# Late modulation work spread across the attention heads, an on-chip broadcast for the first decay rows, and new weight slots around the output projection

A Trainium2 kernel in Tile, reviewed for correctness before it was run.

## The reference

~~~python
import math
import jax, jax.numpy as jnp
from jax import lax
import numpy as np
D_MODEL = 1024
BATCH = 1
SEQ = 512
DEPTH = 1
GRID_W = 64
CTX_LEN = 256
POOL_GROUPS = 4
POOL_WINDOWS = (2, 4, 8, 16)
POOL_WIDTH = D_MODEL
POOL_GROUP_DIM = POOL_WIDTH // POOL_GROUPS
M_HEADS = 4
M_HEAD_DIM = D_MODEL // M_HEADS
M_WIDTH = M_HEADS * M_HEAD_DIM
CONV_W = 3
CHUNK = 128
D_FF = -(-8 * D_MODEL // (3 * 256)) * 256
N_GATE_COLS = 4 * M_HEADS
IN_COLS = POOL_WIDTH + 4 * M_WIDTH + 2 * D_MODEL + N_GATE_COLS
EPS = 1e-6
kernel_name = "hybrid_pool_mlstm_dit_prefix"
def _rmsnorm(x, gain):
    xf = x.astype(jnp.float32)
    y = xf * lax.rsqrt(jnp.mean(xf * xf, axis=-1, keepdims=True) + EPS)
    return y.astype(x.dtype) * gain
def _modulate(x, gain, shift, scale):
    return _rmsnorm(x, gain) * (1 + scale) + shift
def _swiglu(h, w_in, w_out):
    g, u = jnp.split(h @ w_in, 2, axis=-1)
    return (jax.nn.silu(g) * u) @ w_out
def _window_sum(x, w, axis):
    n = x.shape[axis]
    cs = jnp.cumsum(x, axis=axis)
    zero = jnp.zeros_like(lax.slice_in_dim(cs, 0, 1, axis=axis))
    cs = jnp.concatenate([zero, cs], axis=axis)
    t = jnp.arange(n)
    lo = jnp.clip(t - w // 2, 0, n)
    hi = jnp.clip(t + w // 2, 0, n)
    s = jnp.take(cs, hi, axis=axis) - jnp.take(cs, lo, axis=axis)
    return s, (hi - lo).astype(x.dtype)
def _pool_mixer(u, w_pool, scale, on_grid):
    B, N, _ = u.shape
    G = POOL_GROUP_DIM
    uf = u.astype(jnp.float32)
    outs = []
    for g, w in enumerate(POOL_WINDOWS):
        ug = uf[..., g * G:(g + 1) * G]
        if on_grid:
            rows = N // GRID_W
            ug2 = ug.reshape(B, rows, GRID_W, G)
            s_r, cnt_r = _window_sum(ug2, w, 1)
            s_rc, cnt_c = _window_sum(s_r, w, 2)
            mean = (s_rc / (cnt_r[:, None] * cnt_c[None, :])[None, :, :, None]).reshape(B, N, G)
        else:
            s, cnt = _window_sum(ug, w, 1)
            mean = s / cnt[None, :, None]
        outs.append(jnp.einsum('bnc,cd->bnd', (mean - ug).astype(u.dtype), w_pool[g]))
    return jnp.concatenate(outs, axis=-1) * scale
def _short_conv(x, w, b):
    n = x.shape[1]
    pad = CONV_W // 2
    xp = jnp.pad(x, ((0, 0), (pad, pad), (0, 0)))
    y = b
    for j in range(CONV_W):
        y = y + xp[:, j:j + n] * w[j]
    return y
def _to_heads(a):
    B, N, _ = a.shape
    return a.reshape(B, N, M_HEADS, M_HEAD_DIM).transpose(0, 2, 1, 3).astype(jnp.float32)
def _flip_t(a):
    return jnp.flip(a, axis=2)
def _mlstm_prepare(q, k, v, gates_pre, conv_w, conv_b, b_gates):
    qk = jax.nn.silu(_short_conv(jnp.concatenate([q, k], axis=-1), conv_w, conv_b))
    q, k = jnp.split(qk, 2, axis=-1)
    g = (gates_pre + b_gates).astype(jnp.float32).transpose(0, 2, 1)
    i_f, f_f, i_b, f_b = jnp.split(g, 4, axis=1)
    return _to_heads(q) * M_HEAD_DIM ** -0.5, _to_heads(k), _to_heads(v), (i_f, f_f, i_b, f_b)
def _mlstm_scan(q, k, v, i_pre, f_pre, state):
    B, H, N, dk = q.shape
    dv = v.shape[-1]
    L = CHUNK
    nc = N // L
    logf = jax.nn.log_sigmoid(f_pre)
    def to_chunks(a):
        return jnp.moveaxis(a.reshape(B, H, nc, L, *a.shape[3:]), 2, 0)
    mask = jnp.tril(jnp.ones((L, L), dtype=bool))
    def step(carry, inp):
        C0, n0, m0 = carry
        qc, kc, vc, ic, fc = inp
        b = jnp.cumsum(fc, axis=-1)
        a = b + m0[..., None]
        Dm = jnp.where(mask, b[..., :, None] - b[..., None, :] + ic[..., None, :], -jnp.inf)
        m = jnp.maximum(a, jnp.max(Dm, axis=-1))
        S = jnp.einsum('bhtd,bhsd->bhts', qc, kc) * jnp.exp(Dm - m[..., None])
        sa = jnp.exp(a - m)
        num = jnp.einsum('bhts,bhsv->bhtv', S, vc) + sa[..., None] * jnp.einsum('bhtd,bhdv->bhtv', qc, C0)
        den = jnp.sum(S, axis=-1) + sa * jnp.einsum('bhtd,bhd->bht', qc, n0)
        h = num / jnp.maximum(jnp.abs(den), jnp.exp(-m))[..., None]
        bL = b[..., -1]
        w = bL[..., None] - b + ic
        m_new = jnp.maximum(bL + m0, jnp.max(w, axis=-1))
        ws = jnp.exp(w - m_new[..., None])
        s0 = jnp.exp(bL + m0 - m_new)
        C_new = s0[..., None, None] * C0 + jnp.einsum('bhsd,bhsv->bhdv', kc * ws[..., None], vc)
        n_new = s0[..., None] * n0 + jnp.einsum('bhs,bhsd->bhd', ws, kc)
        return (C_new, n_new, m_new), h
    state, hs = lax.scan(step, state, (to_chunks(q), to_chunks(k), to_chunks(v), to_chunks(i_pre), to_chunks(logf)))
    h = jnp.moveaxis(hs, 0, 2).reshape(B, H, N, dv)
    return h, state
def _mlstm_bidir(q, k, v, gates, state_f, state_b):
    i_f, f_f, i_b, f_b = gates
    h_f, st_f = _mlstm_scan(q, k, v, i_f, f_f, state_f)
    h_b, st_b = _mlstm_scan(_flip_t(q), _flip_t(k), _flip_t(v), _flip_t(i_b), _flip_t(f_b), state_b)
    return h_f + _flip_t(h_b), st_f, st_b
def _mlstm_readout(h, o, gain):
    B, H, N, dh = h.shape
    h = h.transpose(0, 2, 1, 3)
    h = h * lax.rsqrt(jnp.mean(h * h, axis=-1, keepdims=True) + EPS)
    h = h.reshape(B, N, H * dh).astype(o.dtype) * gain
    return h * jax.nn.sigmoid(o)
def _token_mixer(a_lat, a_ctx, w_in, b_gates, conv_w, conv_b, w_pool, pool_scale, mh_gain, w_out, with_ctx_out):
    split_at = np.cumsum([POOL_WIDTH, M_WIDTH, M_WIDTH, M_WIDTH, M_WIDTH, D_MODEL, D_MODEL]).tolist()
    p_lat = jnp.split(a_lat @ w_in, split_at, axis=-1)
    p_ctx = jnp.split(a_ctx @ w_in, split_at, axis=-1)
    qc, kc, vc, gc = _mlstm_prepare(p_ctx[1], p_ctx[2], p_ctx[3], p_ctx[7], conv_w, conv_b, b_gates)
    ql, kl, vl, gl = _mlstm_prepare(p_lat[1], p_lat[2], p_lat[3], p_lat[7], conv_w, conv_b, b_gates)
    B = a_ctx.shape[0]
    state0 = (jnp.zeros((B, M_HEADS, M_HEAD_DIM, M_HEAD_DIM), jnp.float32),
              jnp.zeros((B, M_HEADS, M_HEAD_DIM), jnp.float32),
              jnp.zeros((B, M_HEADS), jnp.float32))
    h_ctx, st_f, st_b = _mlstm_bidir(qc, kc, vc, gc, state0, state0)
    h_lat, _, _ = _mlstm_bidir(ql, kl, vl, gl, st_f, st_b)
    def merge(p, h, on_grid):
        pool_out = _pool_mixer(p[0], w_pool, pool_scale, on_grid)
        m_out = _mlstm_readout(h, p[4], mh_gain)
        y = jax.nn.sigmoid(p[5]) * pool_out + jax.nn.sigmoid(p[6]) * m_out
        return y @ w_out
    mix_lat = merge(p_lat, h_lat, True)
    mix_ctx = merge(p_ctx, h_ctx, False) if with_ctx_out else None
    return mix_lat, mix_ctx
def setup_inputs(seed: int = 0) -> dict:
    key = jax.random.key(seed)
    ks = jax.random.split(key, 24)
    def nrm(k, shape, scale):
        return jax.random.normal(k, shape, jnp.float32) * scale
    G = POOL_GROUP_DIM
    gi = nrm(ks[11], (DEPTH, 2, M_HEADS), 0.1)
    gf = jnp.linspace(3.0, 6.0, M_HEADS, dtype=jnp.float32) + nrm(ks[12], (DEPTH, 2, M_HEADS), 0.1)
    b_gates = jnp.stack([gi, gf], axis=2).reshape(DEPTH, N_GATE_COLS)
    return {
        "x": nrm(ks[0], (BATCH, SEQ, D_MODEL), 1.0),
        "c": nrm(ks[1], (BATCH, D_MODEL), 1.0),
        "ctx": nrm(ks[2], (BATCH, CTX_LEN, D_MODEL), 1.0),
        "c_ctx": nrm(ks[3], (D_MODEL,), 1.0),
        "norm_mix": 1.0 + nrm(ks[4], (DEPTH, D_MODEL), 0.02),
        "norm_ffn": 1.0 + nrm(ks[5], (DEPTH, D_MODEL), 0.02),
        "norm_final": 1.0 + nrm(ks[6], (D_MODEL,), 0.02),
        "w_ada": nrm(ks[7], (DEPTH, D_MODEL, 6 * D_MODEL), 0.5 * D_MODEL ** -0.5),
        "b_ada": nrm(ks[8], (DEPTH, 6 * D_MODEL), 0.01),
        "w_in": nrm(ks[9], (DEPTH, D_MODEL, IN_COLS), D_MODEL ** -0.5),
        "b_gates": b_gates,
        "conv_w": nrm(ks[13], (DEPTH, CONV_W, 2 * M_WIDTH), CONV_W ** -0.5),
        "conv_b": nrm(ks[14], (DEPTH, 2 * M_WIDTH), 0.01),
        "w_pool": nrm(ks[15], (DEPTH, POOL_GROUPS, G, G), G ** -0.5),
        "pool_scale": 1.0 + nrm(ks[16], (DEPTH, POOL_WIDTH), 0.1),
        "mh_gain": 1.0 + nrm(ks[17], (DEPTH, M_WIDTH), 0.02),
        "w_out": nrm(ks[18], (DEPTH, D_MODEL, D_MODEL), D_MODEL ** -0.5),
        "w_ffn_in": nrm(ks[19], (DEPTH, D_MODEL, 2 * D_FF), D_MODEL ** -0.5),
        "w_ffn_out": nrm(ks[20], (DEPTH, D_FF, D_MODEL), D_FF ** -0.5),
    }
def reference(x, c, ctx, c_ctx, norm_mix, norm_ffn, norm_final, w_ada, b_ada, w_in, b_gates, conv_w, conv_b,
              w_pool, pool_scale, mh_gain, w_out, w_ffn_in, w_ffn_out):
    xc = ctx
    for l in range(DEPTH):
        last = l == DEPTH - 1
        mod = jax.nn.silu(c) @ w_ada[l] + b_ada[l]
        mod_c = jax.nn.silu(c_ctx) @ w_ada[l] + b_ada[l]
        sh1, sc1, g1, sh2, sc2, g2 = jnp.split(mod[:, None, :], 6, axis=-1)
        csh1, csc1, cg1, csh2, csc2, cg2 = jnp.split(mod_c, 6)
        a_lat = _modulate(x, norm_mix[l], sh1, sc1)
        a_ctx = _modulate(xc, norm_mix[l], csh1, csc1)
        mix_lat, mix_ctx = _token_mixer(a_lat, a_ctx, w_in[l], b_gates[l], conv_w[l], conv_b[l], w_pool[l],
                                        pool_scale[l], mh_gain[l], w_out[l], not last)
        x = x + g1 * mix_lat
        x = x + g2 * _swiglu(_modulate(x, norm_ffn[l], sh2, sc2), w_ffn_in[l], w_ffn_out[l])
        if not last:
            xc = xc + cg1 * mix_ctx
            xc = xc + cg2 * _swiglu(_modulate(xc, norm_ffn[l], csh2, csc2), w_ffn_in[l], w_ffn_out[l])
    return _rmsnorm(x, norm_final)
_drawn_inputs = setup_inputs
def setup_inputs(seed=0):
    import zlib
    import numpy as np
    out = dict(_drawn_inputs(seed))
    spreads = {}
    factors = {'ctx': 4.666,
     'norm_mix': 8.0,
     'norm_ffn': 8.0,
     'norm_final': 7.788,
     'b_ada': 5.3,
     'conv_w': 12.936,
     'conv_b': 64.0,
     'pool_scale': 3.336,
     'mh_gain': 64.0,
     'c_ctx': 4.465}
    for name, (base, spread) in spreads.items():
        noise = np.random.default_rng([zlib.crc32(name.encode()), seed]).standard_normal(out[name].shape)
        drawn = base * np.exp(spread * noise) if base else spread * noise
        out[name] = __import__('jax').numpy.asarray(drawn.astype(out[name].dtype))
    for name, factor in factors.items():
        out[name] = (out[name] * factor).astype(out[name].dtype)
    return out
~~~

## The kernel before

This version passed the check below.

Parts that the change does not touch are left out, as marked.

~~~python
import math
from contextlib import ExitStack
import numpy as np
import concourse.bass as bass
import concourse.tile as tile
from concourse import mybir
from concourse._compat import with_exitstack
F32 = mybir.dt.float32
F32R = mybir.dt.float32r
AF = mybir.ActivationFunctionType
ALU = mybir.AluOpType
PSUM = bass.MemoryType.PSUM
DRAM = bass.MemoryType.DRAM
P = 128
D = 1024
KT = D // P
T = 512
TC = 256
NTOK = (T + TC) // P
H = 4
DH = 256
DFF = 2816
FT = DFF // P
EPS = 1e-6
NEG = -1.0e30
NG = 16
BUFS = {"a": 24, "tmp": 7, "kq": 7, "q": 4, "E": 6, "Sp": 10, "m": 7, "pm": 4, "act": 16, "x1": 8, "oh": 5, "ol": 5}
LINE = 256
NEXT = 48
WMAX = KT // 2 * (DH + NG)
PBW = 15 * 71
FIRST = (24, 40, 25, 41, 8, 9)
C_NM, C_NF, C_NFIN = 0, 8, 16
C_CW, C_CB = 24, 72
C_PS, C_MG, C_C, C_CC, C_BA = 88, 96, 104, 112, 120
NPAR = 168
U0, Q0, K0, O0, G5, G6 = 0, 8, 16, 24, 32, 40
WARM = (27, 2, 0, 1, 0)
NOSYNC = mybir.DependencyInfo(mybir.DependencyClass.NoSync, mybir.DependencyReason.DATA)
@with_exitstack
def layer_kernel(ctx: ExitStack, tc, xT, cT, w0, w1, wv0, wv, wada_a, wada_b, par, crow, bg, wpool,
                 wout, wffi, wffo, icnt, consts, out):
    nc = tc.nc
    V = nc.vector
    cnt = [0]
    pools, homes, stacks = {}, {}, {}
    def open_pool(name, tags, side="left"):
        st = ExitStack()
        p = st.enter_context(tc.tile_pool(name=name, bufs=1, side=side, reuse_waits="tile"))
# ... lines 50 to 55 left out
    def tl(tag, shape, dtype=F32, bufs=1, align=None):
        cnt[0] += 1
        return homes[tag].tile(shape, dtype, name=f"{tag}_{cnt[0]}", tag=tag, bufs=bufs, align_bytes=align)
    def S(tag, dtype=F32):
        return tl(tag, [P, T], dtype, BUFS[tag], LINE)
    ps = ctx.enter_context(tc.tile_pool(name="ps", bufs=4, space=PSUM))
    dram = ctx.enter_context(tc.tile_pool(name="dram", bufs=1, space=DRAM))
    def PS(tag="ps"):
        cnt[0] += 1
        return ps.tile([P, 512], F32, name=f"{tag}{cnt[0]}", tag=tag, bufs=4)
    open_pool("main", ("wr", "wh", "wl", "tmp", "small", "rc", "rc2"))
    open_pool("ap", ("a",), "right")
    open_pool("mix", ("m", "pm", "pa", "pb"), "right")
    open_pool("kqp", ("kq", "q"))
    open_pool("st", ("x", "cx", "ada", "row"))
    def small(shape, nm, dtype=F32, home="small"):
        return homes[home].tile(shape, dtype, name=nm, tag=nm, bufs=1)
# ... lines 73 to 76 left out
    parm = small([P, NPAR], "parm")
    nc.sync.dma_start(parm, par)
    def pcol(base, j):
        return parm[:, base + j:base + j + 1]
# ... lines 81 to 110 left out
    keep_warm(WARM[0], warm)
    def wide(tag, bufs=2):
        return tl(tag, [P, D], F32R, bufs, LINE)
    def wload(src, n, dst=None, skip=0):
        raw = tl("wr", [P, WMAX], F32, 3)
        nc.sync.dma_start(raw[:, :n], src)
# ... lines 117 to 135 left out
    def split(src, h, l):
        nc.scalar.copy(h, src)
        V.tensor_sub(l, src, h.bitcast(F32))
        return h, l
    def tsplit(src, tag):
        return split(src, S(tag, F32R), S(tag, F32R))
    def mm3(dst, wparts, aparts, first=True, last=True, on=False):
        n = len(wparts)
        for i, ((wh, wl), (ah, al)) in enumerate(zip(wparts, aparts)):
# ... lines 145 to 188 left out
    ALL = slice(0, T)
    HALF = (slice(0, T // 2), slice(T // 2, T))
# ... lines 191 to 199 left out
    def mod_rows(k):
# ... lines 201 to 209 left out
        return rows
    def mod_cols(k, rows):
        bank = PS()
        for w in range(2):
# ... lines 214 to 250 left out
    def stage(k, r):
# ... lines 252 to 257 left out
        w_first.append([(wh[:, i * P:(i + 1) * P], wl[:, i * P:(i + 1) * P]) for i in range(len(FIRST))])
    def products(k, lo, hi, parts=((0, 0), (0, 1), (1, 0))):
        for i in range(lo, hi):
            for w, x in parts:
# ... lines 262 to 299 left out
    wv_first += vload(wv0, DH + NG, 1)
    acc0 = dict(zip(FIRST, acc0))
    def conv_part(acc, n, j, dsts=None):
        y = S("tmp")
        nc.scalar.activation(y[:, :n], acc[:, :n], AF.Identity, bias=pcol(C_CB, j), scale=pcol(C_CW, 16 + j))
        V.scalar_tensor_tensor(y[:, 1:n], acc[:, 0:n - 1], pcol(C_CW, j), y[:, 1:n], ALU.mult, ALU.add)
        V.scalar_tensor_tensor(y[:, 0:n - 1], acc[:, 1:n], pcol(C_CW, 32 + j), y[:, 0:n - 1], ALU.mult, ALU.add)
        s = S("tmp")
        tanh_half(s[:, :n], y[:, :n])
        gated(y[:, :n], s[:, :n], y[:, :n])
        return split(y[:, :n], *dsts) if dsts else tsplit(y, "kq")
    def lat_tile(idx):
        if idx in acc0:
            return acc0[idx]
        acc = PS()
        mm3(acc, wload(w1[idx], D)[0], aT)
        return acc
    def crow_setup():
        t = tl("pb", [P, PBW], F32, 2)
        nc.sync.dma_start(crow_s, crow.broadcast_to([P, D]))
        tanh_half(t[:, :D], crow_s)
        gated(crow_s, t[:, :D], crow_s)
    def queries(h):
        return [conv_part(lat_tile(Q0 + 2 * h + dk), T, 2 * h + dk,
                          [tl("q", [P, T + NEXT], F32R, BUFS["q"], LINE)[:, NEXT:] for _ in range(2)]) for dk in range(2)]
    def keys(h):
        ks = []
        kch, kcl = S("kq", F32R), S("kq", F32R)
        for dk in range(2):
            w = wload(w1[K0 + 2 * h + dk], D, None if h else "Sp")[0]
            acc, acc2 = PS(), PS()
            mm3(acc[:, :TC], w, acT)
            mm3(acc2, w, aT)
            o = dk * TC
            ch, cl = conv_part(acc, TC, KT + 2 * h + dk, (kch[:, o:o + TC], kcl[:, o:o + TC]))
            lh, ll = conv_part(acc2, T, KT + 2 * h + dk)
            ks.append([(a[:, i * P:(i + 1) * P], b[:, i * P:(i + 1) * P])
                       for a, b, m in ((ch, cl, 2), (lh, ll, 4)) for i in range(m)])
        return ks
    def pooled(j):
# ... lines 340 to 351 left out
        A = view(tl("pa", [P, PBW]), n, wid)
        nc.gpsimd.memset(A, 0.0)
        nc.scalar.copy(A[:, rl:rl + R, lw:lw + W0], u3)
        steps = [1] + [2 ** (i + 1) for i in range({2: 0, 4: 1, 8: 2, 16: 3}[w])]
        cur = A
        if w <= 8:
            for st in steps:
                B = pb(n - st, wid)
                V.tensor_add(B, cur[:, 0:n - st, :], cur[:, st:n, :])
                cur, n = B, n - st
        else:
            while n > 1:
                B = pb(n // 2, wid)
                V.tensor_add(B, cur[:, 0:n // 2, :], cur[:, n // 2:n, :])
                cur, n = B, n // 2
        cw = wid
        for st in steps:
            B = pb(n, cw - st)
            V.tensor_add(B, cur[:, :, 0:cw - st], cur[:, :, st:cw])
            cur, cw = B, cw - st
        ic = S("tmp")
        nc.sync.dma_start(ic, icnt[j // 2:j // 2 + 1, :].broadcast_to([P, T]))
        mean = S("tmp")
        m3 = mean.rearrange("p (r c) -> p r c", r=R)
        i3 = ic.rearrange("p (r c) -> p r c", r=R)
        V.tensor_mul(m3, cur if n == R else cur.broadcast_to([P, R, W0]), i3)
        V.tensor_sub(m3, m3, A[:, rl:rl + R, lw:lw + W0])
        return tsplit(mean, "pm")
    def pool_mix(g, pp):
        parts, _, _ = wload(wpool[g], 2 * DH)
        ys = []
        for e in range(2):
            acc = PS()
            mm3(acc, [parts[2 * i + e] for i in range(2)], pp)
            y1 = S("tmp")
            nc.scalar.activation(y1, acc, AF.Copy, scale=half_ps[:, 2 * g + e:2 * g + e + 1])
            ys.append(y1)
        return ys
    def tanh_tile(idx, tag):
        s = S(tag)
        tanh_half(s, lat_tile(idx))
        return s
    def mgate(j):
        s = tanh_tile(O0 + j, "m")
        V.tensor_scalar(s, s, 1.0, None, ALU.add)
        mgs[j] = s
        yield
        gated(s, tanh_tile(G6 + j, "tmp"), s)
        yield
    mgs = [None] * KT
    def mgate_all(j):
        for _ in mgate(j):
            pass
    def late_mod(lo, hi):
        for i in range(lo, hi):
            wa = tl("pb", [P, PBW], F32, 2)
            nc.sync.dma_start(wa[:, :D], wada_b[i])
            V.scalar_tensor_tensor(wa[:, :D], wa[:, :D], 0.5, crow_s, ALU.mult, ALU.mult,
                                   accum_out=mods[:, i:i + 1])
    crow_s = small([P, D], "crow_s", home="pa")
    close_pool("st")
    open_pool("att", ("vh", "vl", "Sp", "E", "gate"))
    maskF, maskB = (small([P, P], n, home="gate") for n in ("maskF", "maskB"))
    for i, t in ((2, maskF), (3, maskB)):
        nc.sync.dma_start(t, consts[:, i * P:(i + 1) * P])
    cst = S("tmp")
    nc.sync.dma_start(cst, consts[:, 4 * P:8 * P])
    triU, triL, sel127, sel0 = (cst[:, i * P:(i + 1) * P] for i in range(4))
    def atok(i):
        src = acT if i < 2 else aT
        i -= 0 if i < 2 else 2
        return [(h[:, i * P:(i + 1) * P], l[:, i * P:(i + 1) * P]) for h, l in src]
    bgt = small([P, NG], "bgt", home="gate")
    nc.sync.dma_start(bgt, bg.broadcast_to([P, NG]))
    gif = small([P, 2, 2, 6, H], "gif", home="gate")
    def values(h, wp=None):
        n = DH + NG if h == 0 else DH
        if wp is None:
            wp = vload(wv[h - 1], n, 0) + vload(wv[h - 1], n, 1)
        vh = tl("vh", [P, NTOK, DH + 2], F32R)
        vl = tl("vl", [P, NTOK, DH + 2], F32R)
        nc.gpsimd.memset(vh[:, :, DH:DH + 1].bitcast(F32), 1.0)
        nc.gpsimd.memset(vh[:, :, DH + 1:DH + 2].bitcast(F32), 0.0)
        nc.gpsimd.memset(vl[:, :, DH:DH + 2].bitcast(F32), 0.0)
        accs = {}
        for i, half in ((2, 0), (3, 0), (4, 0), (2, 1), (3, 1), (4, 1), (5, 0), (5, 1), (0, 0), (0, 1), (1, 0), (1, 1)):
            if half == 0:
                accs[i] = PS()
            acc = accs[i]
            for kk in range(4 * half, 4 * half + 4):
                (wh, wl), (ah, al) = wp[kk], atok(i)[kk]
                nc.tensor.matmul(acc[:, :n], ah, wh, start=kk == 0, stop=False)
                nc.tensor.matmul(acc[:, :n], ah, wl, start=False, stop=False)
                nc.tensor.matmul(acc[:, :n], al, wh, start=False, stop=kk == KT - 1)
            if half == 0:
                continue
            if h == 0:
                gsrc = acc[:, DH:DH + NG].rearrange("p (d c h) -> p d c h", d=2, c=2)
                bsrc = bgt.rearrange("p (d c h) -> p d c h", d=2, c=2)
                for d, j in ((0, i), (1, 1 - i if i < 2 else 7 - i)):
                    V.tensor_add(gif[:, :, d, j, :], gsrc[:, d], bsrc[:, d])
            nc.scalar.copy(vh[:, i, :DH], acc[:, :DH])
            V.tensor_sub(vl[:, i, :DH], acc[:, :DH], vh[:, i, :DH].bitcast(F32))
        return vh, vl
    NGC = 2 * 6 * H
    def gates():
        def E(nm, shape=(P, 2, 6, H)):
            return small(list(shape), nm, home="gate")
        def flat(t):
            return t.rearrange("p d j h -> p (d j h)")
        gi, gf = flat(gif[:, 0]), flat(gif[:, 1])
        free = [E(n) for n in ("g_ab", "g_u", "g_w", "g_w2", "g_pl")]
        ab, u, w, w2, pl = (flat(t) for t in free)
        lf = E("g_lf", (P, NGC))
        V.scalar_tensor_tensor(ab, gf, -1.0, gf, ALU.mult, ALU.max)
        nc.scalar.activation(u, ab, AF.Exp, scale=-1.0)
        V.tensor_scalar(w, u, 2.0, None, ALU.add)
        V.reciprocal(w, w)
# ... lines 470 to 474 left out
        V.scalar_tensor_tensor(pl, pl, 1.0, w, ALU.add, ALU.mult)
        V.tensor_scalar(lf, gf, 0.0, None, ALU.min)
        V.scalar_tensor_tensor(lf, pl, -2.0, lf, ALU.mult, ALU.add)
        yield
        hn = NGC // 2
        acc = PS("pat")
        nc.tensor.matmul(acc[:, 0:hn], triU, lf[:, 0:hn], start=True, stop=True)
        nc.tensor.matmul(acc[:, hn:NGC], triL, lf[:, hn:NGC], start=True, stop=True)
        b = E("g_b")
        V.tensor_copy(flat(b), acc[:, :NGC])
        acc = PS("pat")
        nc.tensor.matmul(acc[:, :NGC], ones, lf, start=True, stop=True)
        bL = E("g_bL")
        V.tensor_copy(flat(bL), acc[:, :NGC])
        g = E("g_g")
        V.tensor_sub(flat(g), gi, flat(b))
        Ml = E("g_Ml")
        rowmax = S("tmp")
        for d in range(2):
            acc = PS("pat")
            nc.tensor.transpose(acc[:hn, :P], g[:, d].rearrange("p j h -> p (j h)"), ident)
            row = rowmax[:hn, 2 * d * P:(2 * d + 1) * P]
            V.tensor_copy(row, acc[:hn, :P])
            mr = rowmax[:hn, (2 * d + 1) * P:(2 * d + 2) * P]
            a_, b_ = (row, mr) if d == 0 else (row[:, ::-1], mr[:, ::-1])
            V.tensor_tensor_scan(b_, a_, a_, NEG, ALU.max, ALU.max)
            acc = PS("pat")
            nc.tensor.transpose(acc[:, :hn], mr, ident[:hn, :hn])
            V.tensor_copy(Ml[:, d].rearrange("p j h -> p (j h)"), acc[:, :hn])
        acc = PS("pat")
        for d, sel in ((0, sel127), (1, sel0)):
            nc.tensor.matmul(acc[:, d * hn:(d + 1) * hn], sel, Ml[:, d].rearrange("p j h -> p (j h)"),
                             start=True, stop=True)
        MLb = free[0]
        V.tensor_copy(flat(MLb), acc[:, :NGC])
        m0 = E("g_m0")
        V.memset(m0[:, :, 0, :], 0.0)
        for j in range(5):
            V.tensor_max(m0[:, :, j + 1, :], m0[:, :, j, :], MLb[:, :, j, :])
            V.tensor_add(m0[:, :, j + 1, :], m0[:, :, j + 1, :], bL[:, :, j, :])
        Mr = E("g_Mr")
        V.tensor_max(flat(Mr), flat(m0), flat(Ml))
        nM = E("g_nM", (P, 2, H, 4))
        V.tensor_scalar(nM[:, 0].rearrange("p h j -> p j h"), Mr[:, 0, 2:6, :], -1.0, None, ALU.mult)
        V.tensor_scalar(nM[:, 1].rearrange("p h j -> p j h"), Mr[:, 1, 5:1:-1, :], -1.0, None, ALU.mult)
        acc = PS("pat")
        nc.tensor.transpose(acc[:32, :P], nM.rearrange("p d h j -> p (d h j)"), ident)
        rows = S("tmp")[:32, :P]
        V.tensor_copy(rows, acc[:32, :P])
        rd = dram.tile([32, P], F32, name="rd")
        nc.sync.dma_start(rd, rows)
        gx, c1, em = free[1:4]
        V.tensor_add(flat(gx), flat(g), flat(bL))
        V.tensor_add(flat(c1), flat(m0), flat(bL))
        V.tensor_add(flat(em), flat(b), flat(Mr))
        nc.scalar.activation(flat(em), flat(em), AF.Exp, scale=-1.0)
        G = free[4]
        ws = E("g_ws", (P, 2, 2, 4, H))
        for j in range(1, 5):
            V.tensor_copy(G[:, :, j - 1, :], g[:, :, j - 1, :])
            for d in range(2):
                V.tensor_add(G[:, d, 0:j, :], G[:, d, 0:j, :], bL[:, d, j - 1:j, :].broadcast_to([P, j, H]))
            if j in (2, 4):
                wj = ws[:, (j - 2) // 2]
                for d in range(2):
                    V.tensor_sub(wj[:, d, 0:j, :], G[:, d, 0:j, :], m0[:, d, j:j + 1, :].broadcast_to([P, j, H]))
                    nc.scalar.activation(wj[:, d, 0:j, :], wj[:, d, 0:j, :], AF.Exp)
                    V.tensor_scalar(wj[:, d, 0:j, :], wj[:, d, 0:j, :], 1.0 / 64.0, None, ALU.mult)
        yield dict(g=g, gx=gx, m0=m0, c1=c1, em=em, ws=ws, rd=rd)
    def decays(h, gt, th):
        sa, msk = S("E"), S("tmp")
        nc.sync.dma_start(sa.rearrange("p (d j t) -> p d j t", d=2, j=2),
                          gt["rd"].rearrange("(o d h j) t -> h o d j t", o=1, d=2, h=H)
                          [h][:, :, 2 * th:2 * th + 2, :].broadcast_to([P, 2, 2, P]))
        for d, m in ((0, maskF), (1, maskB)):
            nc.gpsimd.tensor_add(msk[:, d * 256:(d + 1) * 256].rearrange("p (j t) -> p j t", j=2),
                                 sa[:, d * 256:(d + 1) * 256].rearrange("p (j t) -> p j t", j=2),
                                 m.rearrange("p (o t) -> p o t", o=1).broadcast_to([P, 2, P]))
        Es = []
        for d in range(2):
            j0 = 2 + 2 * th if d == 0 else 4 - 2 * th
            def col(nm, j):
                return gt[nm][:, d, j, h:h + 1]
            near, far = (0, 1) if d == 0 else (1, 0)
            blk = lambda t, e: t[:, d * 256 + e * P:d * 256 + (e + 1) * P]
            E = S("E")
            o = {(0, 0): 0, (0, 1): P, (1, 1): 2 * P} if d == 0 else {(0, 0): 0, (1, 0): P, (1, 1): 2 * P}
            for (s_, t_), c in o.items():
                row, bias = ((blk(sa, t_), col("gx", j0)) if s_ != t_ else
                             (blk(msk, t_), col("g", j0 if s_ == near else j0 + 1)))
                nc.scalar.activation(E[:, c:c + P], row, AF.Exp, bias=bias)
            nc.scalar.activation(blk(sa, near), blk(sa, near), AF.Exp, bias=col("m0", j0))
            nc.scalar.activation(blk(sa, far), blk(sa, far), AF.Exp, bias=col("c1", j0))
            Es.append(E)
        return sa, Es
    mT = [None] * KT
    def attention(h, qs, ks, vals, gt, fill):
        vh, vl = vals
        ss, rst = (tl(n, [P, 4], F32, 2) for n in ("ss", "rst"))
        mt = [S("m") for _ in range(2)]
        for e in range(2):
            mT[2 * h + e] = mt[e]
        def scores(th, dec):
            sa, Es = dec
            own = 1 + th
            parts = [[{} for _ in range(NTOK)] for _ in range(2)]
            for pr in (0, 1, 2):
                acc = PS("pat")
                for e in range(2):
                    for dk in range(2):
                        qh, ql = (z[:, th * 256:(th + 1) * 256] for z in qs[dk])
                        kh, kl = ks[dk][2 * pr + e]
                        o = acc[:, e * 256:(e + 1) * 256]
                        nc.tensor.matmul(o, kh, qh, start=dk == 0, stop=False)
                        nc.tensor.matmul(o, kh, ql, start=False, stop=False)
                        nc.tensor.matmul(o, kl, qh, start=False, stop=dk == 1)
                for d in range(2):
                    j0 = 2 + 2 * th if d == 0 else 4 - 2 * th
                    if pr == own:
                        St, n = Es[d], 3 * P
# ... lines 595 to 599 left out
                    elif pr == 0 or (pr < own if d == 0 else pr > own):
                        St, n = S("tmp"), 4 * P
                        for e in range(2):
                            src = 2 * pr + e
                            jp = src if d == 0 else (1 - src if src < 2 else 7 - src)
                            V.scalar_tensor_tensor(St[:, e * 256:(e + 1) * 256], acc[:, e * 256:(e + 1) * 256],
                                                   gt["ws"][:, (j0 - 2) // 2, d, jp, h:h + 1],
                                                   sa[:, d * 256:(d + 1) * 256], ALU.mult, ALU.mult)
                        where = tuple((e, t, e * 256 + t * P) for e in range(2) for t in range(2))
                    else:
# ... lines 610 to 615 left out
        def apply(th, parts):
            hs = []
            for t in range(2):
                i = 2 * th + t
                av, rec = [], []
                for d in range(2):
                    acc = PS("pat")
                    srcs = [s for s in range(NTOK) if t in parts[d][s]]
                    for n, s in enumerate(srcs):
                        sh_, sl_ = parts[d][s][t]
                        o = acc[:, :DH + 2]
                        nc.tensor.matmul(o, sh_, vh[:, s, :], start=n == 0, stop=False)
                        nc.tensor.matmul(o, sh_, vl[:, s, :], start=False, stop=False)
                        nc.tensor.matmul(o, sl_, vh[:, s, :], start=False, stop=n == len(srcs) - 1)
                    r = tl("rec", [P, 1], F32, 6)
                    j = 2 + i if d == 0 else 5 - i
                    V.tensor_max(r, acc[:, DH:DH + 1], gt["em"][:, d, j, h:h + 1])
                    V.scalar_tensor_tensor(r, acc[:, DH:DH + 1], -1.0, r, ALU.mult, ALU.max)
                    V.reciprocal(r, r)
                    av.append(acc)
                    rec.append(r)
                hb = S("tmp")
                nc.scalar.activation(hb[:, :DH], av[1][:, :DH], AF.Copy, scale=rec[1])
                hh = hb[:, DH:2 * DH]
                V.scalar_tensor_tensor(hh, av[0][:, :DH], rec[0], hb[:, :DH], ALU.mult, ALU.add)
                nc.scalar.activation(hb[:, :DH], hh, AF.Square, accum_out=ss[:, i:i + 1])
                hs.append(hh)
            c2 = slice(2 * th, 2 * th + 2)
            V.tensor_scalar(ss[:, c2], ss[:, c2], 1.0 / DH, EPS, ALU.mult, ALU.add)
            nc.gpsimd.tensor_tensor(rst[:, c2], ss[:, c2], mhalf[:, :2], ALU.pow)
            for t in range(2):
                V.tensor_scalar(hs[t], hs[t], rst[:, 2 * th + t:2 * th + t + 1], None, ALU.mult)
            return th, hs
        def turn(th, hs):
            tp = PS("pat")
            for t in range(2):
                for e in range(2):
                    nc.tensor.transpose(tp[:, e * 256 + t * P:e * 256 + (t + 1) * P], hs[t][:, e * P:(e + 1) * P], ident)
            for e in range(2):
                nc.scalar.activation(mt[e][:, th * 256:(th + 1) * 256], tp[:, e * 256:(e + 1) * 256], AF.Copy,
                                     scale=quarter_mg[:, 2 * h + e:2 * h + e + 1])
        p0 = scores(0, decays(h, gt, 0))
        dec = decays(h, gt, 1)
        next(fill)
        a0 = apply(0, p0)
        p1 = scores(1, dec)
        next(fill)
        turn(*a0)
        a1 = apply(1, p1)
        return lambda: turn(*a1)
    for t in ("ss", "rst", "rec"):
        homes[t] = homes["pa"]
    yd = dram.tile([6, P, T], F32, name="yd")
    ylast = []
    def finish(j, y1, mg):
        V.tensor_mul(mg, mg, mT[j])
        V.tensor_add(y1, y1, mg)
        if j < 6:
            nc.sync.dma_start(yd[j], y1)
        else:
            ylast.append(y1)
    ys = [None] * KT
    def y_split(j):
        y = S("tmp")
        nc.sync.dma_start(y, yd[j])
        ys[j] = tsplit(y, "act")
    crow_setup()
    for h in range(H):
# ... lines 684 to 688 left out
        v = values(h, None if h else wv_first)
        if h == 0:
            gen = gates()
            next(gen)
            k_ = keys(0)
            gt = next(gen)
            tg = [tanh_tile(G5 + e, "m") for e in range(2)]
        rest = attention(h, q_, k_, v, gt, mgate((2, 3, 4, 6)[h]))
        if h == H - 1:
            close_pool("att")
            close_pool("kqp")
            open_pool("late1", ("act", "oh", "ol", "gh", "gl"))
            for j in range(6):
                y_split(j)
        pp = [pooled(2 * h + e) for e in range(2)]
        if h == 0:
            q1 = queries(1)
        rest()
        if h > 1:
            mgate_all(2 * h + 1)
        if tg is None and h < H - 1:
            tg = [tanh_tile(G5 + 2 * h + e, "tmp") for e in range(2)]
        yb = pool_mix(h, pp)
        if h == H - 1:
            tg = [tanh_tile(G5 + 2 * h + e, "tmp") for e in range(2)]
        for e in range(2):
            gated(yb[e], tg[e], yb[e])
            finish(2 * h + e, yb[e], mgs[2 * h + e])
        if h < H - 1:
            q_, k_ = queries(h + 1) if h else q1, keys(h + 1)
        late_mod(16 + 11 * (h - 1), min(48, 16 + 11 * h)) if h else None
    lb = small([P, 32], "lb")
    V.tensor_add(lb, mods[:, 16:48], parm[:, C_BA + 16:C_BA + 48])
    g1, sh2, g2 = lb[:, 0:8], lb[:, 8:16], lb[:, 24:32]
    sc2 = small([P, 8], "sc2")
    V.tensor_add(sc2, mods[:, 32:40], bnf1)
    V.tensor_mul(sc2, sc2, parm[:, C_NF:C_NF + 8])
    for j in (6, 7):
        ys[j] = tsplit(ylast[j - 6], "act")
    close_pool("mix")
    close_pool("ap")
    open_pool("late2", ("x1", "hp"), "right")
    open_pool("late3", ("sg", "ur"))
    def half(parts, c):
        return [(h[:, c], l[:, c]) for h, l in parts]
    st1 = SumSq((T // 2,))
    SumSq.free = True
    x1 = []
    for j in range(KT):
        xr = S("x1")
        nc.sync.dma_start(xr, xT[:, j * T:(j + 1) * T])
        x1.append(xr)
    def proj_out(j, w, c, acc=None):
        if acc is None:
            acc = PS()
            mm3(acc[:, c], w, half(ys, c))
        V.scalar_tensor_tensor(x1[j][:, c], acc[:, c], g1[:, j:j + 1], x1[j][:, c], ALU.mult, ALU.add)
        for c_ in ((c,) if c != ALL else HALF):
            st1.add(x1[j][:, c_], c_)
    NW = 4
    accs = []
    for j in range(2):
        accs.append((PS(), wload(wout[j], D)[0]))
        mm3(accs[j][0], accs[j][1][:6], ys[:6], last=False)
    for j, (acc, w) in enumerate(accs):
        mm3(acc, w[6:], ys[6:], first=False)
        proj_out(j, None, ALL, acc)
    for j in range(2, NW):
        proj_out(j, wload(wout[j], D)[0], ALL)
    wo = {j: wload(wout[j], D, "wide" if j < NW + 2 else ("oh", "ol"))[0] for j in range(NW, KT)}
    hp = [tl("hp", [P, NEXT + 7 * D], F32R, 2, LINE) for _ in range(2)]
    B11, B21, B22, N1, N2, T3, T4 = ([t[:, NEXT + i * D:NEXT + (i + 1) * D] for t in hp] for i in range(7))
    B12 = None
    def kt(q, k):
        return tuple(t[:, k * TC:(k + 1) * TC] for t in q)
    def hpart(c):
        if c == HALF[0]:
            return [kt(q, k) for q in (B11, B21) for k in range(4)]
        return B12 + [kt(B22, k) for k in range(4)]
    def norm_first(k, c, r):
        t = S("tmp")[:, :TC]
        V.scalar_tensor_tensor(t, x1[k][:, c], sc2[:, k:k + 1], r, ALU.mult, ALU.mult)
        return t
    def norm_rest(k, c, t, full, between):
        h, l = hpart(c)[k]
# ... lines 774 to 786 left out
    def total(dst, f):
# ... lines 788 to 792 left out
        return parts
    act = [None] * FT
    def act_tiles(j):
        act[j] = (S("act", F32R), S("act", F32R))
        return act[j]
    def ptiles(h, l, o=0):
        return [(h[:, o + i * P:o + (i + 1) * P], l[:, o + i * P:o + (i + 1) * P]) for i in range(4)]
    def prepare(j):
        a = tl("wr", [P, WMAX], F32, 3)[:, :D]
        b = tl("ur", [P, D], F32, 2)
        nc.sync.dma_start(b, wffi[2 * j + 1])
        nc.sync.dma_start(a, wffi[2 * j])
        a11, a12, a21, a22 = a[:, :T], a[:, T:], b[:, :T], b[:, T:]
        p = {}
        def direct(nm, w, dram=None):
            h, l = S("oh", F32R), S("ol", F32R)
            nc.scalar.copy(h, w)
            if dram is None:
                V.tensor_sub(l, w, h.bitcast(F32))
# ... lines 812 to 815 left out
        def summed(names, o, h, l):
            split(sg[:, o:o + D], h, l)
            for e, nm in enumerate(names):
                p[nm] = ptiles(h, l, e * T)
        yield
        sg = tl("sg", [P, 2 * D], F32, 1, LINE)
        s1, s2, s3, s4 = (sg[:, i * T:(i + 1) * T] for i in range(4))
        direct("A11", a11)
        V.tensor_add(s1, a22, a21)
        V.tensor_add(s2, s1, a11)
        summed(("S1", "S2"), 0, wide("gh"), wide("gl"))
        yield
        direct("A12", a12, wffi[2 * j][:, T:])
        yield
        V.tensor_add(s3, a11, a21)
        V.tensor_add(s4, s2, a12)
        yield
        summed(("S3", "S4"), D, *(tl(t, [P, WMAX], F32R, 2, LINE)[:, :D] for t in ("wh", "wl")))
        yield
        direct("A22", a22, wffi[2 * j + 1][:, T:])
        yield p
    def prepared(j):
        for p in prepare(j):
# ... lines 839 to 841 left out
    def front(j, p):
        n = j % 3
        x, w, z, y = (banks[i][:, :TC] for i in (n, 3, 4 + j % 2, 6 + j % 2))
        mm3(x, p["A11"], [kt(B11, k) for k in range(4)])
        nc.scalar.copy(z, x)
        yield
        mm3(w, p["S1"], [kt(N1, k) for k in range(4)])
        q = S("tmp")
        nc.scalar.copy(q[:, :TC], w)
        yield
        mm3(x, p["S2"], [kt(N2, k) for k in range(4)], first=False, on=True)
        V.tensor_add(y, x, q[:, :TC])
        yield
        mm3(z, p["A12"], [kt(B21, k) for k in range(4)], first=False, on=True)
        s = S("tmp")
        nc.scalar.activation(s[:, :TC], z, AF.Silu)
        yield p, x, y, q, s
    def back(j, p, x, y, q, s):
        dst = act_tiles(j)
        mm3(x, p["S3"], [kt(T3, k) for k in range(4)], first=False, on=True)
        V.tensor_add(q[:, TC:], x, q[:, :TC])
        yield
        mm3(y, p["S4"], [kt(B22, k) for k in range(4)], first=False, on=True)
        nc.scalar.activation(s[:, TC:], y, AF.Silu)
        V.scalar_tensor_tensor(s[:, TC:], q[:, TC:], -1.0, s[:, TC:], ALU.mult, ALU.mult)
        yield
        mm3(x, p["A22"], [kt(T4, k) for k in range(4)], first=False, on=True)
        V.scalar_tensor_tensor(s[:, :TC], x, -1.0, s[:, :TC], ALU.mult, ALU.mult)
        split(s, *dst)
        yield
    def strassen(lo, hi, p=None):
        prev = None
        p = p or prepared(lo)
        for j in range(lo, hi + 1):
            f = front(j, p) if j < hi else None
            if j + 1 < hi:
                p = prepared(j + 1)
            b = back(j - 1, *prev) if prev else iter(())
# ... lines 880 to 888 left out
            next(b, None)
    for j in range(NW, KT):
        proj_out(j, wo[j], HALF[0])
    proj_out(NW, wo[NW], HALF[1])
    sd = st1.rstd_cols(HALF[0])
    proj_out(NW + 1, wo[NW + 1], HALF[1])
    sg0 = tl("sg", [P, 2 * D], F32, 1, LINE)
    whole = {nm: [sg0[:, (2 * q + i) * T:(2 * q + i + 1) * T] for i in range(2)] for q, nm in enumerate(("11", "21"))}
    r = st1.rstd_rows(sd, HALF[0])
    norm_tiles(HALF[0], r, lambda k: whole_at(("11", "21")[k // 4], k % 4))
    for j in range(NW + 2, KT):
        proj_out(j, wo[j], HALF[1])
    NP = 3
    pw = []
    for j in range(2):
        d = "wide" if j else None
        pw.append((wload(wffi[2 * j], D, d)[0], wload(wffi[2 * j + 1], D, d)[0], act_tiles(j)))
    b12 = [(S("act", F32R), S("act", F32R)) for _ in range(2)]
    B12 = [tuple(t[:, e * TC:(e + 1) * TC] for t in z) for z in b12 for e in range(2)]
    for nm in ("12", "22"):
        whole[nm] = [S("act") for _ in range(2)]
    class Half:
        def __init__(self, j, c):
            self.c, (self.wg, self.wu, self.dst) = c, pw[j]
            self.accg, self.accu, self.s = PS(), PS(), S("tmp")
        def gate(self):
            mm3(self.accg[:, self.c], self.wg, hpart(self.c))
        def up(self):
            mm3(self.accu[:, self.c], self.wu, hpart(self.c))
        def silu(self):
            nc.scalar.activation(self.s[:, self.c], self.accg[:, self.c], AF.Silu)
        def mul(self):
            V.tensor_mul(self.s[:, self.c], self.s[:, self.c], self.accu[:, self.c])
            nc.scalar.copy(self.dst[0][:, self.c], self.s[:, self.c])
        def low(self):
            V.tensor_sub(self.dst[1][:, self.c], self.s[:, self.c], self.dst[0][:, self.c].bitcast(F32))
    with tc.manual_schedule(engines={mybir.EngineType.PE, mybir.EngineType.Activation, mybir.EngineType.DVE}):
        e = Half(0, HALF[0])
        e.gate()
# ... lines 928 to 935 left out
        norm_tiles(HALF[1], r, lambda k: whole_at(("12", "22")[k // 4], k % 4),
                   lambda k: {0: e.low, 4: f.silu}.get(k, int)())
        f.mul()
        w11, w12, w21, w22 = (whole[n] for n in ("11", "12", "21", "22"))
        n1 = total(("11", N1), lambda i: V.tensor_sub(w11[i], w11[i], w12[i]))
        f.low()
        e = Half(0, HALF[1])
        e.gate()
# ... lines 944 to 947 left out
        e.silu()
        wg2 = wload(wffi[4], D)[0]
        whole["t4"] = [S("tmp") for _ in range(2)]
        t4 = total(("t4", T4), lambda i: V.scalar_tensor_tensor(whole["t4"][i], w22[i], -1.0, w21[i], ALU.mult, ALU.subtract))
        e.mul()
# ... lines 953 to 955 left out
        n2()
        e.low()
        f.silu()
        pw.append((wg2, wload(wffi[5], D)[0], act_tiles(2)))
        t3()
        t4()
# ... lines 962 to 964 left out
        e.up()
        f.low()
        p = prepare(NP)
        next(p)
# ... lines 969 to 975 left out
        next(p)
        e.low()
        f.silu()
        next(p)
# ... lines 980 to 984 left out
    turn_ = [0]
    def ffn_out(j, c, w, c0, c1):
        turn_[0] += 1
        acc = banks[turn_[0] % 3]
        mm3(acc[:, c], w, half(act[c0:c1], c))
        V.scalar_tensor_tensor(x1[j][:, c], acc[:, c], g2[:, j:j + 1], x1[j][:, c], ALU.mult, ALU.add)
        if c1 == FT:
            for c_ in ((c,) if c != ALL else HALF):
                st2.add(x1[j][:, c_], c_)
    def wchunk(j, c0, c1, dst=None, skip=0):
        return wload(wffo[j][:, c0 * P:c1 * P], (c1 - c0) * P, dst, skip)[0]
    for i in range(4, 8):
# ... lines 997 to 1028 left out
def _cols(w, n=P):
    K, N = w.shape
# ... lines 1031 to 1050 left out
def kernel(**inputs):
# ... lines 1052 to 1091 left out
    args = [nc.dram_tensor(k, v.shape, mybir.dt.from_np(v.dtype), kind="ExternalInput").ap() for k, v in arrays.items()]
    args.append(nc.dram_tensor("out_0", (P, KT * T), F32, kind="ExternalOutput").ap())
# ... lines 1094 to 1099 left out
~~~

## The change

The change takes the 32 late `w_ada` reductions out of the end of heads 1 to 3 and hands them out in small groups. Each group is ordered on VectorE behind an instruction that closes a piece of critical work. For the first head and first half, the row-maximum broadcast no longer waits for a DRAM round trip: TensorE picks each row with a broadcast identity column. Weights for `wout` tiles 2 to 7 and the first FFN tiles move to other slot tags, so that they can be loaded and split before the earlier weights are released.

~~~diff
--- before.py
+++ after.py
@@ -1,4 +1,5 @@
+import itertools
 import math
 from contextlib import ExitStack
 import numpy as np
 import concourse.bass as bass
@@ -375,9 +376,13 @@
         m3 = mean.rearrange("p (r c) -> p r c", r=R)
         i3 = ic.rearrange("p (r c) -> p r c", r=R)
         V.tensor_mul(m3, cur if n == R else cur.broadcast_to([P, R, W0]), i3)
         V.tensor_sub(m3, m3, A[:, rl:rl + R, lw:lw + W0])
-        return tsplit(mean, "pm")
+        h, l = S("pm", F32R), S("pm", F32R)
+        nc.scalar.copy(h, mean)
+        drained.append(V.tensor_sub(l, mean, h.bitcast(F32)))
+        return h, l
+    drained = []
     def pool_mix(g, pp):
         parts, _, _ = wload(wpool[g], 2 * DH)
         ys = []
         for e in range(2):
@@ -401,14 +406,16 @@
     mgs = [None] * KT
     def mgate_all(j):
         for _ in mgate(j):
             pass
-    def late_mod(lo, hi):
-        for i in range(lo, hi):
+    late = iter(range(16, 48))
+    def late_mod(n, behind):
+        for i in itertools.islice(late, n):
             wa = tl("pb", [P, PBW], F32, 2)
             nc.sync.dma_start(wa[:, :D], wada_b[i])
-            V.scalar_tensor_tensor(wa[:, :D], wa[:, :D], 0.5, crow_s, ALU.mult, ALU.mult,
-                                   accum_out=mods[:, i:i + 1])
+            with tc.issue_after(behind.ins):
+                V.scalar_tensor_tensor(wa[:, :D], wa[:, :D], 0.5, crow_s, ALU.mult, ALU.mult,
+                                       accum_out=mods[:, i:i + 1])
     crow_s = small([P, D], "crow_s", home="pa")
     close_pool("st")
     open_pool("att", ("vh", "vl", "Sp", "E", "gate"))
     maskF, maskB = (small([P, P], n, home="gate") for n in ("maskF", "maskB"))
@@ -450,9 +457,11 @@
                 bsrc = bgt.rearrange("p (d c h) -> p d c h", d=2, c=2)
                 for d, j in ((0, i), (1, 1 - i if i < 2 else 7 - i)):
                     V.tensor_add(gif[:, :, d, j, :], gsrc[:, d], bsrc[:, d])
             nc.scalar.copy(vh[:, i, :DH], acc[:, :DH])
-            V.tensor_sub(vl[:, i, :DH], acc[:, :DH], vh[:, i, :DH].bitcast(F32))
+            low = V.tensor_sub(vl[:, i, :DH], acc[:, :DH], vh[:, i, :DH].bitcast(F32))
+            if h and i > 1:
+                late_mod(1, low)
         return vh, vl
     NGC = 2 * 6 * H
     def gates():
         def E(nm, shape=(P, 2, 6, H)):
@@ -522,8 +531,14 @@
         rows = S("tmp")[:32, :P]
         V.tensor_copy(rows, acc[:32, :P])
         rd = dram.tile([32, P], F32, name="rd")
         nc.sync.dma_start(rd, rows)
+        acc = PS("pat")
+        for k in range(4):
+            i = k // 2 * 16 + k % 2
+            nc.tensor.matmul(acc[:, k * P:(k + 1) * P], ident[:32, i:i + 1].broadcast_to([32, P]), rows, start=True, stop=True)
+        sa0 = S("E")
+        V.tensor_copy(sa0, acc)
         gx, c1, em = free[1:4]
         V.tensor_add(flat(gx), flat(g), flat(bL))
         V.tensor_add(flat(c1), flat(m0), flat(bL))
         V.tensor_add(flat(em), flat(b), flat(Mr))
@@ -539,14 +554,15 @@
                 for d in range(2):
                     V.tensor_sub(wj[:, d, 0:j, :], G[:, d, 0:j, :], m0[:, d, j:j + 1, :].broadcast_to([P, j, H]))
                     nc.scalar.activation(wj[:, d, 0:j, :], wj[:, d, 0:j, :], AF.Exp)
                     V.tensor_scalar(wj[:, d, 0:j, :], wj[:, d, 0:j, :], 1.0 / 64.0, None, ALU.mult)
-        yield dict(g=g, gx=gx, m0=m0, c1=c1, em=em, ws=ws, rd=rd)
+        yield dict(g=g, gx=gx, m0=m0, c1=c1, em=em, ws=ws, rd=rd, sa0=sa0)
     def decays(h, gt, th):
-        sa, msk = S("E"), S("tmp")
-        nc.sync.dma_start(sa.rearrange("p (d j t) -> p d j t", d=2, j=2),
-                          gt["rd"].rearrange("(o d h j) t -> h o d j t", o=1, d=2, h=H)
-                          [h][:, :, 2 * th:2 * th + 2, :].broadcast_to([P, 2, 2, P]))
+        sa, msk = gt["sa0"] if h + th == 0 else S("E"), S("tmp")
+        if h + th:
+            nc.sync.dma_start(sa.rearrange("p (d j t) -> p d j t", d=2, j=2),
+                              gt["rd"].rearrange("(o d h j) t -> h o d j t", o=1, d=2, h=H)
+                              [h][:, :, 2 * th:2 * th + 2, :].broadcast_to([P, 2, 2, P]))
         for d, m in ((0, maskF), (1, maskB)):
             nc.gpsimd.tensor_add(msk[:, d * 256:(d + 1) * 256].rearrange("p (j t) -> p j t", j=2),
                                  sa[:, d * 256:(d + 1) * 256].rearrange("p (j t) -> p j t", j=2),
                                  m.rearrange("p (o t) -> p o t", o=1).broadcast_to([P, 2, P]))
@@ -643,9 +659,10 @@
             c2 = slice(2 * th, 2 * th + 2)
             V.tensor_scalar(ss[:, c2], ss[:, c2], 1.0 / DH, EPS, ALU.mult, ALU.add)
             nc.gpsimd.tensor_tensor(rst[:, c2], ss[:, c2], mhalf[:, :2], ALU.pow)
             for t in range(2):
-                V.tensor_scalar(hs[t], hs[t], rst[:, 2 * th + t:2 * th + t + 1], None, ALU.mult)
+                done = V.tensor_scalar(hs[t], hs[t], rst[:, 2 * th + t:2 * th + t + 1], None, ALU.mult)
+            late_mod(3 if th else int(h > 0), done)
             return th, hs
         def turn(th, hs):
             tp = PS("pat")
             for t in range(2):
@@ -700,8 +717,9 @@
             open_pool("late1", ("act", "oh", "ol", "gh", "gl"))
             for j in range(6):
                 y_split(j)
         pp = [pooled(2 * h + e) for e in range(2)]
+        late_mod((3, 2, 2, 0)[h], drained[-1])
         if h == 0:
             q1 = queries(1)
         rest()
         if h > 1:
@@ -715,17 +733,18 @@
             gated(yb[e], tg[e], yb[e])
             finish(2 * h + e, yb[e], mgs[2 * h + e])
         if h < H - 1:
             q_, k_ = queries(h + 1) if h else q1, keys(h + 1)
-        late_mod(16 + 11 * (h - 1), min(48, 16 + 11 * h)) if h else None
     lb = small([P, 32], "lb")
     V.tensor_add(lb, mods[:, 16:48], parm[:, C_BA + 16:C_BA + 48])
     g1, sh2, g2 = lb[:, 0:8], lb[:, 8:16], lb[:, 24:32]
     sc2 = small([P, 8], "sc2")
     V.tensor_add(sc2, mods[:, 32:40], bnf1)
     V.tensor_mul(sc2, sc2, parm[:, C_NF:C_NF + 8])
     for j in (6, 7):
-        ys[j] = tsplit(ylast[j - 6], "act")
+        ys[j] = S("act", F32R), S("act", F32R)
+        nc.scalar.copy(ys[j][0], ylast[j - 6])
+        ylow = V.tensor_sub(ys[j][1], ylast[j - 6], ys[j][0].bitcast(F32))
     close_pool("mix")
     close_pool("ap")
     open_pool("late2", ("x1", "hp"), "right")
     open_pool("late3", ("sg", "ur"))
@@ -749,14 +768,17 @@
     accs = []
     for j in range(2):
         accs.append((PS(), wload(wout[j], D)[0]))
         mm3(accs[j][0], accs[j][1][:6], ys[:6], last=False)
+    with tc.issue_after(ylow.ins):
+        w23 = [wload(wout[j], D, "wide")[0] for j in (2, 3)]
     for j, (acc, w) in enumerate(accs):
         mm3(acc, w[6:], ys[6:], first=False)
         proj_out(j, None, ALL, acc)
     for j in range(2, NW):
-        proj_out(j, wload(wout[j], D)[0], ALL)
-    wo = {j: wload(wout[j], D, "wide" if j < NW + 2 else ("oh", "ol"))[0] for j in range(NW, KT)}
+        proj_out(j, w23[j - 2], ALL)
+    with tc.issue_after(ylow.ins):
+        wo = {j: wload(wout[j], D, ("oh", "ol") if j < NW + 2 else None)[0] for j in range(NW, KT)}
     hp = [tl("hp", [P, NEXT + 7 * D], F32R, 2, LINE) for _ in range(2)]
     B11, B21, B22, N1, N2, T3, T4 = ([t[:, NEXT + i * D:NEXT + (i + 1) * D] for t in hp] for i in range(7))
     B12 = None
     def kt(q, k):
@@ -900,9 +922,9 @@
         proj_out(j, wo[j], HALF[1])
     NP = 3
     pw = []
     for j in range(2):
-        d = "wide" if j else None
+        d = ("oh", "ol") if j else "wide"
         pw.append((wload(wffi[2 * j], D, d)[0], wload(wffi[2 * j + 1], D, d)[0], act_tiles(j)))
     b12 = [(S("act", F32R), S("act", F32R)) for _ in range(2)]
     B12 = [tuple(t[:, e * TC:(e + 1) * TC] for t in z) for z in b12 for e in range(2)]
     for nm in ("12", "22"):
~~~

## The check

The check is the build for the chip, then a run in the instruction-level simulator with its race detector on. The run must end, and the outputs must be finite and agree with the reference within bounds. The ways it can end:

A. it passes
B. a data race: two accesses to the same memory (SBUF, PSUM or DRAM) that nothing orders, a PSUM bank conflict among them
C. a semaphore race: a wait that different increments can meet, or an increment or clear that is not ordered with a wait and can change what the wait sees
D. deadlock or hang: instructions wait on each other for ever, whether the build finds the cycle, the simulator stops, or the run times out
E. NaN or inf turns up in an output or on the way
F. wrong values: finite, but they differ from the reference by more than the check allows
G. a read of memory that was never written or still holds another tile's data, or an access out of bounds
H. the build refuses the kernel: no space, an operand or instruction that the hardware rules do not allow, or a check of the builder such as low-precision accumulation
I. the chip stops the program with an error

## The review, before the run

**Late modulation count.** `late = iter(range(16, 48))` holds 32 items.
- Head 0 takes 0 and 3 in `apply` and 3 after `pooled`, which is 6.
- Heads 1 and 2 each take 4 in `values` (`h and i > 1`, finished tiles 2, 3, 4, 5), 1 + 3 in `apply` and 2 after `pooled`. The running total is 26.
- Head 3 takes 4 and 1, then the request for 3 receives the last one.

The total is exactly 32, so every column of `mods[:, 16:48]` is written before `lb` reads it. The index into `wada_b` is unchanged.

**Ring `pb`, 2 slots.** Each `wa` is filled by DMA and consumed by the next VectorE instruction. `pooled` is never interrupted by a `late_mod`, so its two live tiles do not meet a `wa`. In program order at most two are live.

The ordering edges from `issue_after(behind.ins)` all point to earlier code: `low`, `done`, `drained[-1]`. None of those instructions waits for a later `pb` tile. With first writes in code order and every wait pointing backwards, no slot cycle forms. The edges carry no data dependency that needs a semaphore, because `wa`, `crow_s` and `mods` share no tile with `vl`, `hs` or the `pm` low part.

**`sa0`.** `nM` is flattened as `(d h j)`, so row = 16d + 4h + j. For h = 0 and th = 0 the wanted rows are 0, 1, 16, 17. `i = k // 2 * 16 + k % 2` gives these in the `(d j t)` order that `decays` expects.

The stationary operand is `ident[:32, i:i+1]` with a zero free step, so every output partition receives row i. Both operands start at partition 0 with K = 32 and are fp32. The existing cumulative sums and `sel127` broadcasts already use fp32 matmuls.

The four matmuls each use `start=True` on disjoint 128-column ranges of one bank. The Trainium skill's page "PSUM — Partial Sum Buffer" says such a start clears the written bits and leaves the data. Nothing accumulates here, and the `triU`/`triL` pair already uses this pattern. All 512 columns are written before `V.tensor_copy(sa0, acc)`.

**Rings `E`, `pat`, `tmp`.** `sa0` takes the place in tag `E` that the first `sa` had, so head 0 still uses 6 of 6 in the same order. The new `pat` bank is released after one copy. `rows` gains TensorE readers, which Tile tracks, and no `tmp` tile is added. The conditional in `decays` parses as a pair, and only h + th = 0 skips the DMA.

**Weight slots.**
- `wh`/`wl` (2): `wout` 0 and 1, then `wo[6]`, `wo[7]`, then `wffi[4]`, `wffi[5]`. The first pair finishes in `mm3(acc, w[6:], ...)` before `wo` is loaded. The second finishes in the last `proj_out` loop before `wg2`.
- `wide` (2): `w23`, then `pw[0]`, then the S1/S2 sums of `prepare`. Each user ends before the next begins.
- `oh`/`ol` (5): `wo[4]` and `wo[5]`, then `pw[1]`, then A11. A 1024-column weight needs two 512-column tiles, so two weights need 4 of 5. `wo[4]` and `wo[5]` finish in `proj_out(NW + 1, wo[NW + 1], HALF[1])` or earlier, before `pw`. `f.low()` before `prepare(NP)` implies that the `pw[1]` products are already issued.
- `wr` (3): the order still follows the code, and nothing that `ylow` needs is loaded after `w23`.

**Lifetimes.** `late1` is open before `w23`. All `pb` uses end before `close_pool("mix")`. The split written out for `ys[6]`, `ys[7]` and `pm` allocates the same tiles in the same order as `tsplit`.

**Least trusted place.** The zero-step stationary operand is new in the visible code, so a builder rule could refuse it. The omitted body of `wload` decides the slot arithmetic for the tuple destination, though the earlier version already held two 1024-column weights there.

A 88%, B 2%, C 1%, D 3%, E 1%, F 2%, G 1%, H 2%, I 0%.

Forecast: A

## The result

The version passed the check. It also gave the right result on a Trainium2 chip.

## Which parts matter

Each of these was run through the same check:

- the change without its part at lines 526 to 548 (from `gx, c1, em = free[1:4]`) of the kernel before: passed the check

## Why

The version passed the check and gave the right result on a Trainium2 chip. The change without its part at lines 526 to 548, which is the `sa0` broadcast, also passed. The remaining parts therefore stand on their own, and adding the broadcast to them does no harm. The places below hold by the code.

**Every late column is written once.** `late = iter(range(16, 48))` is shared by all call sites.
- Head 0 takes 0 and 3 in `apply`, then 3 after `pooled`, which makes 6.
- Heads 1 and 2 each take 4 in `values`, 1 and 3 in `apply`, and 2 after `pooled`, which brings the total to 26.
- Head 3 takes 4, then 1, then the one item left of the 3 it asks for. That makes 32.

The calls ask for 34 items in all, two more than there are. A share smaller by more than that, such as 0 in place of 2 after `pooled` in two heads, would leave two columns of `mods` unwritten. `V.tensor_add(lb, mods[:, 16:48], ...)` would then read them. `islice` hides a surplus and does not report a shortage.

**The ordering edges point backwards.** `low`, `done`, `drained[-1]` and `ylow` are each traced before the block that names them. In code order the waiter comes after its holder, and the holder needs no tile allocated later. An edge onto an instruction that itself needed a later `pb` tile could close a cycle with the two slots of that tag.

**`sa0` holds the right rows.** `nM` is flattened as `(d h j)`, so the row number is 16d + 4h + j. For head 0 and the first half, `i = k // 2 * 16 + k % 2` gives 0, 1, 16 and 17, in the `(d j t)` order that `decays` reads. `ident[:32, i:i + 1]` holds a one at row i and zeros elsewhere, so each product is that row of `rows` on all 128 partitions. The limit of 32 matters: `rows` is `S("tmp")[:32, :P]`, and a contraction over 128 partitions would have read bytes that `V.tensor_copy(rows, acc[:32, :P])` never wrote.

**One bank, four starts.** Each matmul is a whole group on its own 128 columns, and together they cover all 512 before `V.tensor_copy(sa0, acc)`. A later start clears written bits only, so earlier data stays. Had two of these groups been interleaved accumulations, the second start would have made the first overwrite its partial sum.

**`sa0` is used once.** `decays` overwrites it through `nc.scalar.activation(blk(sa, near), blk(sa, near), AF.Exp, ...)`. The guard `h + th == 0` confines it to one use. A guard on `th` alone would have made later heads name a tile whose values belong to head 0 and are already exponentiated. Head 0 takes six `E` tiles, counting `sa0`, and there are six slots.

**Weight slots.** Two weights under `wide` and two under `("oh", "ol")` are live at a time. Two 512-column tiles per 1024-column weight use four of the five `oh` slots. `w23` is consumed by `proj_out(j, w23[j - 2], ALL)` before `pw[0]` takes those slots. `wo[4]` and `wo[5]` are consumed by `proj_out(NW + 1, wo[NW + 1], HALF[1])` or earlier, before `pw[1]`.

**Not settled.** Neither the late modulation nor the weight slots were left out in a run, so no run isolates them. The slips named here were not run. The body of `wload` and parts of the manual schedule are left out above, so the slot releases there are inferred. Nothing shows whether the change is faster.

## On a chip

A chip run is shown and it gave the right result, so the zero-step stationary operand and the fp32 row broadcast work there for these inputs. The Trainium skill's page "PSUM — Partial Sum Buffer" says the chip raises no error when one group's start clears another's bits. What keeps `sa0` clear of that is that each of the four matmuls is a whole group on its own columns, which the code shows.

## The review in hindsight

The forecast was right. The deciding steps were the count of 32 late items across call sites, the row formula 16d + 4h + j checked against `i`, and the slot count per tag for each weight. Each closes a way to fail with numbers taken from code.

One real gap is in the `sa0` paragraph. It says both operands start at partition 0 with K = 32, but does not check that all 32 rows of `rows` are written and finite. Every row enters every sum multiplied by zero or one, so a single NaN would spread to its column of all four blocks of `sa0`, on every partition. `V.tensor_copy(rows, acc[:32, :P])` settles that they are written. The review also did not mention that `decays` exponentiates `sa` in place. With `sa0` holding the rows of head 0 and the first half alone, that is a second reason why the guard must cover both `h` and `th`.

The place it trusted least, the zero-step stationary operand, was accepted by the build. The second doubt, the tuple destination of `wload`, was fairly marked as resting on lines left out.

## What to carry to other kernels

When work moves from one fixed range to a shared iterator, add up the items taken at every call site and compare the total with what the later reader needs, because an iterator taken through `islice` that runs out or is left over makes no noise. When a matmul against an identity column replaces a broadcast through DRAM, check the row formula against the flattening order, the contraction length against the rows written, that each start flag in the bank begins a group on its own columns, and that no other group in that bank and quadrant is still accumulating when it is issued. When weights change slot tags, count tiles per weight and name the last reader of the previous holder.
